# A change to a kernel

A Trainium2 kernel in raw Bass. Each change is traced through the code before it is run; then its result is given, and at the end why.

## The inputs

From the reference program:

~~~python
D_MODEL = 2048
BATCH = 1
SEQ = 256
DEPTH = 1
MIX_WIDTH = D_MODEL
POOL_WIDTH = MIX_WIDTH // 2
POOL_WINDOWS = (2, 4, 8, 16)
POOL_GROUP = POOL_WIDTH // len(POOL_WINDOWS)
ATTN_WIDTH = MIX_WIDTH - POOL_WIDTH
HEAD_DIM = 128
N_HEADS = ATTN_WIDTH // HEAD_DIM
DILATED_PATTERNS = ((128, 1), (512, 4), (2048, 16))
MAX_WINDOW = max(w for w, _ in DILATED_PATTERNS)
Q_BLOCK = 128
IN_WIDTH = POOL_WIDTH + 3 * ATTN_WIDTH
D_FF = 4 * D_MODEL
NORM_EPS = 1e-6
N_BRANCH = 4
BRANCH_WIDTH = 512
EPS = 1e-6
N_MOD = 6
DA_HEADS = 4
DA_QK_DIM = 64
DA_V_DIM = 128
N_BUCKETS = 32
MAX_DISTANCE = 128
ML_HEADS = 4
ML_DIM = 128
ML_CONV = 4
GLA_HEADS = 4
GLA_DK = 64
GLA_DV = 128
GLA_RANK = 16
GLA_TAU = 16.0
CHUNK = 64
S5_CH = 16
S5_GROUPS = BRANCH_WIDTH // S5_CH
S5_STATE = 64
FFN_HIDDEN = -(-(8 * D_MODEL) // (3 * 256)) * 256
DA_QK_W = DA_HEADS * 2 * DA_QK_DIM
DA_V_W = DA_HEADS * DA_V_DIM
ML_W = ML_HEADS * ML_DIM
GLA_K_W = GLA_HEADS * GLA_DK
GLA_V_W = GLA_HEADS * GLA_DV
def setup_inputs(seed=0):
    out = dict(first_inputs(seed))
    for name, value in second_inputs(seed + 1).items():
        if name != "x":
            out[name + "_2"] = value
    return out
def setup_inputs(seed=0):
    import zlib
    import numpy as np
    out = dict(_drawn_inputs(seed))
    spreads = {}
    factors = {'ada_b_2': 3.315,
     'norm_g_2': 7.569,
     'gla_ba_2': 6.012,
     's5_a_re_2': 64.0,
     's5_a_im_2': 64.0,
     's5_log_dt_2': 64.0,
     's5_b_re_2': 64.0,
     's5_b_im_2': 64.0,
     's5_c_re_2': 64.0,
     's5_c_im_2': 64.0,
     's5_glu_b_2': 64.0,
     'b_gate_2': 36.443,
     'rel_bias_2': 7.784}
    for name, (base, spread) in spreads.items():
        noise = np.random.default_rng([zlib.crc32(name.encode()), seed]).standard_normal(out[name].shape)
        drawn = base * np.exp(spread * noise) if base else spread * noise
        out[name] = __import__('jax').numpy.asarray(drawn.astype(out[name].dtype))
    for name, factor in factors.items():
        out[name] = (out[name] * factor).astype(out[name].dtype)
    return out
~~~

## The kernel

This version passes the check below. Parts that the changes do not touch are left out, as marked.

~~~python
from contextlib import ExitStack
import numpy as np
import concourse.bass as bass
from concourse import mybir
F32 = mybir.dt.float32
F32R = mybir.dt.float32r
ALU = mybir.AluOpType
ACT = mybir.ActivationFunctionType
AX_X = mybir.AxisListType.X
P = 128
S = 256
D = 2048
KT = D // P
TT = S // P
EPS = 1e-6
NEG = -1e30
UK = 2
COLS = 512
FT = COLS // P
RAW = 4
LEAD = 4
# ... lines 22 to 24 left out
FFN = 5632
MLP_SUPER = D_FF // COLS
FFN_SUPER = FFN // COLS
R_IN, R_OUT, R_MLP, R_IN2, R_GATE, R_OUT2, R_FFN = 0, 8, 12, 44, 56, 76, 80
H_IN, H_OUT, H_MLP, H_IN2, H_GATE, H_OUT2, H_FFN = 0, 7, 11, 51, 61, 77, 79
def out_evicted(i):
    return H_OUT + i // 2 + 2
OUT_GROUPS = [(0, 0), (1, 0), (0, 1), (1, 1), (2, 0), (2, 1), (3, 0), (3, 1)]
UG = UA // 2
# ... lines 34 to 37 left out
POOL_PAD = max(POOL_WINDOWS)
# ... lines 39 to 41 left out
IN_ORDER = (2, 6, 4, 3, 5, 1, 0, 7)
# ... lines 43 to 60 left out
BR_HEADS = 4
# ... lines 62 to 94 left out
CW = P + S
SMALL_UNITS = 4
SMALL_K = KT // SMALL_UNITS
# ... lines 98 to 114 left out
CONST = {}
# ... lines 116 to 154 left out
    for part, n in enumerate(("s5_b_re_2", "s5_b_im_2")):
# ... lines 156 to 163 left out
    for at, col, n in ((0, COL_GATES, BR_HEADS), (32, COL_GATES + BR_HEADS, BR_HEADS), (64, COL_GLA_A, GLA_RANK)):
# ... lines 165 to 168 left out
    cols = [w[:, in2_col(c):in2_col(c) + COLS].reshape(UA // 2, WIDE_K, P, 2, WIDE_COLS).transpose(3, 0, 2, 1, 4) for c in WIDE]
# ... lines 170 to 172 left out
    cols = [w[:, IN_ORDER[p] * COLS:(IN_ORDER[p] + 1) * COLS].reshape(UA // 2, WIDE_K, P, 2, WIDE_COLS).transpose(3, 0, 2, 1, 4)
            for p in IN_WIDE]
# ... lines 175 to 179 left out
    for qt, (at, keys) in enumerate(((0, P), (P, S))):
# ... lines 181 to 218 left out
def two_blocks(nc, a, consts, columns, x_by_dim, s5_in, s5_blocks, small_in, wide_in1, wide_in2, out):
    ctx = ExitStack()
    def sb(name, shape, dt=F32):
        return ctx.enter_context(nc.sbuf_tensor(name, shape, dt))
    sem = {n: ctx.enter_context(nc.semaphore(n)) for n in SEMS}
    x_in = [ctx.enter_context(nc.semaphore(f"x_in{i}")) for i in range(4)]
    raw_landed = [ctx.enter_context(nc.semaphore(f"raw_landed{i}")) for i in range(RAW)]
    ada_landed = [ctx.enter_context(nc.semaphore(f"ada_landed{i}")) for i in range(ADA_RING)]
    drained = [sem["drained0"], sem["drained1"]]
# ... lines 228 to 232 left out
    hid_hi = sb("hid_hi_part", [P, 2, FT, S], F32R)
    hid_lo = sb("hid_lo_part", [P, 2, FT, S], F32R)
    w_raw = sb("w_raw", [P, RAW, UK, COLS])
# ... lines 236 to 243 left out
    mod_parts = sb("mod_parts", [P, 4, ADA_COLS // QUAD])
    mod_total = sb("mod_total", [QUAD, ADA_COLS // QUAD])
    gains = sb("gains", [P, P])
    gain5, gain6, gain7, gain8 = (gains[:, i * KT:(i + 1) * KT] for i in range(1, 5))
    gain_rows = arena[:, 71, 0:P]
    sums = sb("token_sums", [P, 6, TT, 4])
    tok_var, tok_guess, tok_inv = (sb(n, [P, 8 * TT]) for n in ("tok_var", "tok_guess", "tok_inv"))
    st = sb("st", [P, 2, 16])
    lam = arena[:, 52, :].rearrange("p (a b) -> p a b", a=4)
    lam_prod = arena[:, 53, 0:2 * DA_DIM].rearrange("p (a b) -> p a b", a=2)
    lam_s = sb("lam_s", [P, 8])
    bias_all = sb("bias_table", [P, BR_HEADS])
# ... lines 256 to 261 stand in the diff
    BT = sb("BT", [P, TT, BR_HEADS])
    s5c = [sb(n, [P, 16, S5_CH]) for n in ("s5c_re", "s5c_im")]
    s5pow = [sb(n, [P, 8, 16]) for n in ("s5pow_re", "s5pow_im")]
    s5v = sb("s5v", [P, 16, 16])
    gain_scratch = nc.dram_tensor("gain_scratch", [2, D], F32, kind="Internal")
# ... lines 267 to 272 left out
    def C(name, rows=P, lo=0, n=None):
        at, w = CONST[name]
# ... lines 275 to 278 left out
    def T(t, n=None):
        return arena[:, t, :] if n is None else arena[:, t:t + n, :]
# ... lines 281 to 283 left out
    def held(buf, u):
        return flat(buf[:, u]).rearrange("p (k n) -> p k n", k=UK)
# ... lines 286 to 304 left out
    def span(t, off, n):
        return arena[:, :, :].rearrange("p a b -> p (a b)")[:, t * S + off:t * S + off + n]
    pool_bufs = [span(40, 2 * (POOL_PAD + S) * i, 2 * (POOL_PAD + S)).rearrange("p (a b) -> p a b", a=2) for i in range(2)]
    x_tok = flat(x[:, :, :]).rearrange("p (t d) -> p t d", t=TT)
    def tok(t, n):
        return span(t, 0, TT * n).rearrange("p (t d) -> p t d", t=TT)
    def part(c):
        return slice(c * COLS, (c + 1) * COLS)
# ... lines 313 to 315 left out
    Y_TOK, SCALED_TOK = tok(32, D), tok(0, D)
    MIX_TOK, ACC_TOK, LAST_TOK = tok(0, D), tok(0, D), tok(32, D)
    wide = span(48, 0, D)
# ... lines 319 to 323 left out
    def quad(q):
        return slice(q * QUAD, (q + 1) * QUAD)
    XT = 16
# ... lines 327 to 332 stand in the diff
    SUM_X, SUM_MLP, SUM_MID, SUM_Y, SUM_MIX, SUM_FFN, SUM_POOL, SUM_HEADS = range(8)
    SUM_BRANCH = {1: SUM_POOL, 2: SUM_HEADS}
    def inverse(i, t):
        return tok_inv[:, TT * i + t:TT * i + t + 1]
# ... lines 337 to 349 left out
    def _(sp):
        def load_x(i):
            k0, k1 = X_PIECES[i]
            sp.dma_start(T(XT + k0, k1 - k0), x_by_dim[:, k0:k1]).then_inc(x_in[i], 16)
# ... lines 354 to 356 left out
        def load(R, j, src, cond=True):
            if cond:
                sp.wait_ge(sem["lo_ready"], R * 8 + (j - RAW + 1))
            sp.dma_start(w_raw[:, j % RAW], src).then_inc(raw_landed[j % RAW], 16)
        def load_gate_rows(g):
            sp.wait_ge(sem["gate_bias"], g + 1)
            sp.dma_start(gate_raw, a["b_gate_2"][0][g // 4, part(g % 4)].partition_broadcast(P)).then_inc(sem["gate_rows_in"], 16)
# ... lines 364 to 376 left out
        first = slice(IN_ORDER[0] * COLS, (IN_ORDER[0] + 1) * COLS)
# ... lines 378 to 425 left out
            sp.wait_ge(sem["lo_ready"], in2_before(3, q))
            for k in range(0, SMALL_K, UK):
                sp.dma_start(small(w_raw, q)[:, k:k + UK], small_in[q, :, k:k + UK]).then_inc(raw_landed[q], 16)
        for c, q in IN2_UNITS:
# ... lines 430 to 434 left out
            else:
                col = in2_col(c)
                if (c, q) >= (4, 0):
                    sp.wait_ge(sem["lo_ready"], in2_before(c, q))
# ... lines 439 to 451 left out
        for q in range(2 * UA):
            col = 0 if q < UA else FFN
# ... lines 454 to 464 left out
        R = R_FFN + 2 + 3 * (FFN_SUPER - 3)
        for j in range(6 * UA):
            ada(ADA_LAST, j, G_FFN, ada_cols(G_FFN))
            c, q = FFN_SUPER - 3 + j // (3 * UA), j % (3 * UA)
            if q < 2 * UA:
                col = (c + 1) * COLS + (0 if q < UA else FFN)
                load(R, j, w_ffn_in[q % UA, :, :, col:col + COLS])
            else:
                n, k = (q - 2 * UA) // UB, q % UB
                load(R, j, w_ffn_out[UB * c + k, :, :, n * COLS:(n + 1) * COLS])
# ... lines 475 to 485 stand in the diff
            return nc.tensor.matmul(o, w, r, start=start, stop=stop, skip_group_check=True)
        def unit(R, j, s, hi, lo, k0, first, last, ftiles=FT):
            pe.wait_ge(sem["lo_ready"], R * 8 + (j + 1))
            slot = j % LEAD
            for f in range(ftiles):
                o = SETS[s][f // 2][:, (f % 2) * S:(f % 2 + 1) * S]
                cols = slice(f * P, (f + 1) * P)
                for k in range(UK):
                    mm(o, w_hi[:, slot, k, cols], hi[:, k0 + k], start=first and k == 0 and f % 2 == 0, stop=False)
                    mm(o, w_hi[:, slot, k, cols], lo[:, k0 + k], start=False, stop=False)
                    m = mm(o, w_lo[:, slot, k, cols], hi[:, k0 + k], start=False, stop=last and k == UK - 1)
            m.then_inc(sem["unit_done"], 1)
        def early_unit(j, s, last):
# ... lines 499 to 509 left out
            pe.wait_ge(sem["hi_ready"], R_IN * 8 + (j + 1))
            for k in range(1 if j == 0 else 0, UK):
                high(k)
            pe.wait_ge(sem["lo_ready"], R_IN * 8 + (j + 1))
# ... lines 514 to 519 left out
            pe.wait_ge(sem["lo_ready"], R * 8 + (j + 1))
# ... lines 521 to 528 left out
        def token_half(j, s, t, hi, lo, k0, first, last, keep=0):
# ... lines 530 to 536 left out
        def chunk(R, j0, H, s, hi=hop_hi, lo=hop_lo, nu=UA, ftiles=FT, ready=None, between=None):
# ... lines 538 to 544 left out
        def token_chunk(R, j0, H, s, hi=hop_hi, lo=hop_lo, nu=UA, ready=None, between=None):
# ... lines 546 to 557 left out
                pe.wait_ge(sem["lo_ready"], in2_done(c, q))
# ... lines 559 to 571 left out
                pe.wait_ge(sem["lo_ready"], R_IN * 8 + UA * p + q + 1)
# ... lines 573 to 703 left out
        def down(R, j0, H, s0, par, ready, between=None):
# ... lines 705 to 726 left out
        R, H = R_MLP + 29, H_MLP + 35
# ... lines 728 to 742 left out
        def staggered_chunk(n, R, H, src, between=None):
# ... lines 744 to 749 left out
                        pe.wait_ge(sem["lo_ready"], R * 8 + (q + 1))
# ... lines 751 to 762 left out
        def tiled_down(R, j0, H, hi, lo, before_last=None):
# ... lines 764 to 769 left out
                        pe.wait_ge(sem["lo_ready"], R * 8 + (j0 + q + 1))
# ... lines 771 to 776 left out
                        m.then_inc(sem["half_done"], 1)
# ... lines 778 to 790 left out
            pe.wait_ge(sem["lo_ready"], in2_done(3, q))
# ... lines 792 to 1001 left out
            pe.wait_ge(sem["lo_ready"], R_OUT2 * 8 + (3 * UA + q + 1))
            m = token_half(3 * UA + q, 1, 0, hop_hi, hop_lo, UK * q, False, q == UA - 1)
        m.then_inc(sem["half_done"], 1)
# ... lines 1005 to 1011 left out
        def ffn_step(R, H, at, par, m, between=None):
# ... lines 1013 to 1019 left out
        R, H = R_FFN + 2 + 6 * PAIRS, H_FFN + 1 + 6 * PAIRS
# ... lines 1021 to 1035 left out
    def _(act):
        def copy(o, i, scale=1.0):
            return nc.scalar.activation(o, i, ACT.Copy, scale=scale)
        def split(R, j, first=False, cols=COLS):
# ... lines 1040 to 1042 left out
            copy(w_hi[:, j % LEAD, :, 0:cols], w_raw[:, j % RAW, :, 0:cols]).then_inc(sem["hi_ready"], 1)
        def held_split(R, j):
            act.wait_ge(raw_landed[j % RAW], (R * (8 // RAW) + j // RAW) * 16 + 16)
            copy(held(hid_hi, j), w_raw[:, j % RAW]).then_inc(sem["hi_ready"], 1)
# ... lines 1047 to 1066 left out
            act.wait_ge(sem["tok_var"], k)
            cols = slice(TT * i, TT * (i + n))
            inverse_root(tok_guess[:, cols], tok_var[:, cols]).then_inc(sem["tok_guess"], 1)
        def evict_turned(n, c, banks, scale, bias=None):
# ... lines 1071 to 1080 left out
        def then(ins):
            chained[0] += 1
            ins.then_inc(sem["act_chain"], 1)
            act.wait_ge(sem["act_chain"], chained[0])
        def inverse_root(o, v):
            return nc.scalar.activation(o, v, ACT.Abs_reciprocal_sqrt)
# ... lines 1087 to 1105 left out
                copy(w_hi[:, 0, 1], w_raw[:, 0, 1]).then_inc(sem["hi_ready"], 1)
            else:
                split(R_IN, b, first=b < LEAD)
        def first_mixer(u):
# ... lines 1110 to 1115 left out
                    m.then_inc(sem["tok_sums"], 1)
# ... lines 1117 to 1130 left out
            for h in range(HEADS):
                if u == SCORES_AT[h] + 1:
                    act.wait_ge(sem["a_negmax"], h + 1)
                    e = span(46, CW * (h % 2), CW)
                    for qt, cols in enumerate((slice(0, P), slice(P, CW))):
                        m = nc.scalar.activation(e[:, cols], e[:, cols], ACT.Exp, scale=A_SCALE,
                                                 bias=st[:, h % 2, 2 + qt:3 + qt])
# ... lines 1138 to 1146 left out
            for i, first in enumerate((0, 2)):
                if u == (57, 59)[i]:
                    for g, bank in zip(POOL_ORDER[first:first + 2], ((4, 5), (6, 7))[i]):
                        act.wait_ge(sem["pool_psum"], POOL_ORDER.index(g) + 1)
                        for f in range(2):
                            m = nc.scalar.activation(T(2 * g + f), PS[bank][:, f * S:(f + 1) * S], ACT.Copy,
                                                     scale=vec("pool_scale", 2 * g + f))
# ... lines 1154 to 1220 left out
            copy(hid_hi[:, par], T(HID_T, FT)).then_inc(sem["hid_hi"], 1)
# ... lines 1222 to 1225 left out
            i.then_inc(sem["hid_hi"], 1)
        for j in range(UA):
            split(R_MLP, j + LEAD)
            if j == 0:
                act.wait_ge(drained[1], H_MLP + 1)
                token_square(SUM_MLP, 3, x_tok, 40).then_inc(sem["tok_sums"], 1)
# ... lines 1232 to 1255 left out
        def both_squares():
            act.wait_ge(drained[0], H_IN2)
            act.wait_ge(sem["s_spilled"], 16 * S5_TILES)
            token_square(SUM_MID, 0, x_tok, 16)
            act.wait_ge(sem["half_gained"], 1)
            return token_square(SUM_Y, 0, Y_TOK, 20)
        def half_square(n, t, spare):
# ... lines 1263 to 1276 stand in the diff
            copy(hop_hi[:, 2 * b:2 * b + 2, cols], T(XT + 2 * b, 2)[:, :, cols]).then_inc(sem["hop_hi"], 1)
        def act_rest_pair(n, c, gain, shift):
            act.wait_ge(sem["x_turned"], TURNED[n] + 2 * STAGGER + c - 1)
            act.wait_ge(sem["xT_ready"], KEPT[n] + 2 * STAGGER + 2 * (c - 2))
            for f in range(2):
                k = FT * c + f
                m = nc.scalar.activation(T(XT + k), PS[(4, 6)[c % 2]][:, f * S:(f + 1) * S],
                                         ACT.Identity, scale=gain[:, k:k + 1], bias=mod[:, shift * KT + k:shift * KT + k + 1])
# ... lines 1285 to 1301 left out
        def act_turned_half(n, t, b, gain, shift):
            act.wait_ge(sem["x_turned"], TURNED[n] + STAGGER * t + b + 1)
            act.wait_ge(sem["xT_ready"], KEPT[n] + STAGGER * t + b)
            for k in range(2 * b, 2 * b + 2):
                m = nc.scalar.activation(T(XT + k)[:, t * P:(t + 1) * P], PS[4 + b][:, (k % 2) * P:(k % 2 + 1) * P], ACT.Identity,
                                         scale=gain[:, k:k + 1], bias=mod[:, shift * KT + k:shift * KT + k + 1])
# ... lines 1308 to 1314 left out
        half_square(3, 0, 8).then_inc(sem["tok_sums"], 1)
# ... lines 1316 to 1324 left out
        half_square(3, 1, 28).then_inc(sem["tok_sums"], 1)
# ... lines 1326 to 1332 left out
        def projection_unit(c, q):
            ahead = in2_ahead(c, q)
            slot = ahead[1] % LEAD
            at = UA * ahead[0] + ahead[1] + (UA - LEAD if ahead[0] == 3 else 0)
# ... lines 1337 to 1339 left out
                copy(small(w_hi, slot), small(w_raw, slot)).then_inc(sem["hi_ready"], 2)
            else:
                copy(w_hi[:, slot], w_raw[:, slot]).then_inc(sem["hi_ready"], 1)
# ... lines 1343 to 1371 left out
        for h in range(BR_HEADS):
            c = 4 + h
            for q in range(UA):
                projection_unit(c, q)
                wide_lo(c, q)
                if q in (1, 2):
# ... lines 1378 to 1380 left out
                    for qt, cols in enumerate((slice(0, P), slice(P, CW))):
                        i = nc.scalar.activation(e[:, cols], e[:, cols], ACT.Exp, bias=st[:, 0, 2 * m + qt:2 * m + qt + 1],
                                                 accum_out=st[:, 1, 2 * m + qt:2 * m + qt + 1])
# ... lines 1384 to 1489 left out
        def last_steps(u):
# ... lines 1491 to 1495 left out
            if u == 2:
                act.wait_ge(sem["s_glu_psum"], 1)
                for f in range(4):
                    m = nc.scalar.activation(T(28 + f), PS[4 + f // 2][:, (f % 2) * S:(f % 2 + 1) * S], ACT.Sigmoid,
                                             bias=vec("s5_glu_b_2", f))
                m.then_inc(sem["s_glu"], 1)
        for i in range(4):
            source = (0, 4, 0, 24)[i]
            for j in range(40):
                split(R_GATE + 5 * i, j + LEAD)
                if j == (4 if i == 3 else 0):
# ... lines 1507 to 1509 left out
                    copy(hid_hi[:, 0], T(source, FT)).then_inc(sem["op_hi"], 1)
# ... lines 1511 to 1540 left out
                    copy(hop_hi[:, UK * b:UK * b + UK], T(16 + UK * b, UK)).then_inc(sem["merged_hi"], 1)
        def mix_square(c, t, junk):
# ... lines 1543 to 1551 stand in the diff
                act.wait_ge(sem["merged_turned"], 4)
                for b in range(2):
                    copy(hop_hi[:, 12 + 2 * b:14 + 2 * b], halves(PS[5 + b][:])).then_inc(sem["merged_hi"], 1)
            if j % UA == UA - 1:
                c = j // UA
                for t in range(TT):
                    m = mix_square(c, t, span(24, t * COLS, COLS))
                m.then_inc(sem["mix_read"], 1)
# ... lines 1560 to 1577 stand in the diff
        hi_half(7, 0, 1)
# ... lines 1579 to 1591 stand in the diff
            hi_half(7, 1, b + 1)
        def product_hi(par, m):
            act.wait_ge(sem["hid_turned"], m + MLP_SUPER)
            copy(hid_hi[:, par], T(PROD_T, FT)).then_inc(sem["hid_hi"], 1)
# ... lines 1596 to 1616 left out
        R, m = R_FFN + 2 + 6 * PAIRS, 2 * PAIRS + MLP_SUPER
# ... lines 1618 to 1628 left out
        inverse_root(tok_guess[:, TT * SUM_MID:TT * SUM_MID + 1], tok_var[:, TT * SUM_MID:TT * SUM_MID + 1])
        for j in range(UA - LEAD):
            split(R + 6, j + LEAD)
        for c in range(2):
            act.wait_ge(drained[c], R_END_H)
            token_square(SUM_FFN, c, ACC_TOK, (24, 28)[c])
        def final_square(n, t, spare):
            act.wait_ge(sem["half_added"], 4 + 2 * t + n - 2 + 1)
# ... lines 1637 to 1645 stand in the diff
        steps = [0]
        def then(ins):
            steps[0] += 1
            ins.then_inc(sem["dve_chain"], 1)
            dve.wait_ge(sem["dve_chain"], steps[0])
        def stt(o, i0, scalar, i1, op0, op1, **k):
            return V.scalar_tensor_tensor(o, i0, scalar, i1, op0, op1, **k)
        def split(R, j, cols=COLS):
            dve.wait_ge(sem["hi_ready"], R * 8 + (j + 1))
            V.tensor_tensor(w_lo[:, j % LEAD, :, 0:cols], w_raw[:, j % RAW, :, 0:cols],
                            w_hi[:, j % LEAD, :, 0:cols].bitcast(F32), ALU.subtract).then_inc(sem["lo_ready"], 1)
# ... lines 1657 to 1662 stand in the diff
            dve.wait_ge(sem["unit_done"], R * 8 + (j + 1))
            for t in range(TT):
                m = V.tensor_tensor(at[:, t, part(c)], SETS[s][t][:], at[:, t, part(c)], ALU.add)
            m.then_inc(drained[s], 1)
        def newton(o, v, guess):
# ... lines 1668 to 1673 stand in the diff
            then(V.reduce_sum(v, sums[:, i], axis=AX_X))
            V.tensor_scalar(v, v, 1.0 / D, EPS, ALU.mult, ALU.add).then_inc(sem["tok_var"], 1)
        def token_inverse(k, i, n=1):
            cols = slice(TT * i, TT * (i + n))
            dve.wait_ge(sem["tok_guess"], k)
            then(newton(tok_inv[:, cols], tok_var[:, cols], tok_guess[:, cols]))
        def branch_lo(first, n, name):
            for k in range(first, first + n):
                i = HOP[1] + (k + BRANCH_TILES // 2) % BRANCH_TILES if k < BRANCH_TILES else HOP[2] + k - BRANCH_TILES
                dve.wait_ge(sem["hop_hi"], i + 1)
                stt(hop_lo[:, k], T(k), vec(name, k % BRANCH_TILES), hop_hi[:, k].bitcast(F32),
                    ALU.mult, ALU.subtract).then_inc(sem["hop_ready"], 1)
# ... lines 1686 to 1692 left out
        def add_branch(i):
            c, half = OUT_GROUPS[i]
# ... lines 1695 to 1699 left out
        def lo_pair(n, b):
            dve.wait_ge(sem["hop_hi"], HOP[n] + 2 * (b + 1))
            V.tensor_tensor(hop_lo[:, 2 * b:2 * b + 2], T(XT + 2 * b, 2), hop_hi[:, 2 * b:2 * b + 2].bitcast(F32),
                            ALU.subtract).then_inc(sem["hop_ready"], 2)
# ... lines 1704 to 1706 left out
        V.memset(bias_all[:], 1.0).then_inc(sem["dve_chain"], 1)
        steps[0] += 1
        dve.wait_ge(sem["dve_chain"], 1)
# ... lines 1710 to 1766 left out
        def first_mixer(u):
            for h in range(HEADS):
# ... lines 1769 to 1780 left out
                if u == SCORES_AT[h] + 2:
                    dve.wait_ge(sem["a_exp"], h + 1)
                    for qt, cols in enumerate(QT):
                        m = stt(s[:, cols], s[:, cols], 1.0, C("count")[:, cols], ALU.mult, ALU.mult,
                                accum_out=stat[:, 4 + qt:5 + qt])
# ... lines 1786 to 1790 left out
        def pool_end(g):
            dve.wait_ge(sem["pool_summed"], POOL_ORDER.index(g) + 1)
            u, total = T(2 * g, 2), pool_bufs[POOL_BUFS[g][-1]]
            scale = C("poolfix", lo=g * POOL_PAD, n=POOL_PAD).unsqueeze(1).to_broadcast([P, 2, POOL_PAD])
# ... lines 1795 to 1890 left out
                token_variance(1, SUM_X, sem["tok_sums"], 1)
# ... lines 1892 to 1932 left out
            dve.wait_ge(sem["hid_hi"], m + 1)
# ... lines 1934 to 1948 left out
                token_variance(2, SUM_MLP, sem["tok_sums"], 2)
# ... lines 1950 to 1956 left out
            dve.wait_ge(sem["hid_hi"], m + 1)
# ... lines 1958 to 1992 left out
        def lo_half(n, t, b):
            cols = slice(t * P, (t + 1) * P)
            dve.wait_ge(sem["hop_hi"], HOP[n] + STAGGER * t + b + 1)
            V.tensor_tensor(hop_lo[:, 2 * b:2 * b + 2, cols], T(XT + 2 * b, 2)[:, :, cols],
                            hop_hi[:, 2 * b:2 * b + 2, cols].bitcast(F32), ALU.subtract).then_inc(sem["hop_ready"], 1)
# ... lines 1998 to 2017 left out
        def last_part(n, t):
            k = 2 * t + n - 2
            if t == 0:
                dve.wait_ge(sem["half_done"], n - 1)
            else:
                dve.wait_ge(sem["unit_done"], (R_MLP + 29) * 8 + 20 + UB * (n - 1))
            V.tensor_tensor(x_tok[:, t, part(n)], SETS[n % 2][t][:], x_tok[:, t, part(n)], ALU.add).then_inc(sem["half_added"], 1)
            dve.wait_ge(sem["half_added"], k + 1)
# ... lines 2026 to 2051 stand in the diff
        split(R_IN2, 1)
        lo_half(5, 0, 1)
        last_part(3, 1)
# ... lines 2055 to 2062 stand in the diff
        mid_scaled(0, part(2))
        turned_half(5, 1, 1, gain5, 0)
# ... lines 2065 to 2067 left out
        turned_half(5, 1, 3, gain5, 0)
        lo_half(5, 1, 2)
# ... lines 2070 to 2075 stand in the diff
            dve.wait_ge(sem["hi_ready"], in2_done(*ahead))
            if ahead[0] == 3:
                V.tensor_tensor(small(w_lo, slot), small(w_raw, slot), small(w_hi, slot).bitcast(F32),
                                ALU.subtract).then_inc(sem["lo_ready"], 2)
            else:
                V.tensor_tensor(w_lo[:, slot], w_raw[:, slot], w_hi[:, slot].bitcast(F32), ALU.subtract).then_inc(sem["lo_ready"], 1)
# ... lines 2082 to 2178 left out
        def mlstm_scores(h):
# ... lines 2180 to 2182 left out
            for qt, cols in enumerate(QT):
                m = stt(e[:, cols], PS[5][:, cols], ML_SCALE, e[:, cols], ALU.mult, ALU.mult,
                        accum_out=st[:, 1, 4 + qt:5 + qt])
# ... lines 2186 to 2357 left out
        for i in range(4):
            R, H = R_GATE + 5 * i, H_GATE + 4 * i
            source = (0, 4, 0, 24)[i]
            for j in range(40):
# ... lines 2362 to 2364 left out
                if j == (5 if i == 3 else 1):
                    dve.wait_ge(sem["op_hi"], i + 1)
                    V.tensor_tensor(hid_lo[:, 0], T(source, FT), hid_hi[:, 0].bitcast(F32),
                                    ALU.subtract).then_inc(sem["hid_ready"], 1)
# ... lines 2369 to 2383 left out
                if i == 3 and 0 <= b < 6:
                    dve.wait_ge(sem["merged_hi"], b + 1)
                    V.tensor_tensor(hop_lo[:, UK * b:UK * b + UK], T(16 + UK * b, UK), hop_hi[:, UK * b:UK * b + UK].bitcast(F32),
# ... lines 2387 to 2404 stand in the diff
        for j in range(4 * UA - LEAD):
            split(R_OUT2, j + LEAD)
            if j == 3:
                dve.wait_ge(sem["merged_hi"], UA)
                for b in range(2):
                    V.tensor_tensor(hop_lo[:, 12 + 2 * b:14 + 2 * b], halves(PS[5 + b][:]),
                                    hop_hi[:, 12 + 2 * b:14 + 2 * b].bitcast(F32), ALU.subtract).then_inc(sem["merged_ready"], 1)
# ... lines 2412 to 2416 left out
            if j == 26:
                dve.wait_ge(sem["mod_ready"], G_FFN)
                then(stt(gain7, mod[:, 4 * KT:5 * KT], 1.0, vec("norm_g_2", 2 * KT, KT), ALU.add, ALU.mult))
            if j % UA == UA - 1:
                c = j // UA
                dve.wait_ge(sem["wide_in"], 32)
                dve.wait_ge(sem["mix_read"], c + 1)
                for t in range(TT):
                    m = gained_mix(c, t)
# ... lines 2426 to 2461 stand in the diff
        turned_half(7, 1, 1, gain7, 3)
        lo_half(7, 1, 0)
# ... lines 2464 to 2481 left out
        def product_lo(par, m):
            dve.wait_ge(sem["hid_hi"], m + 1)
            V.tensor_tensor(hid_lo[:, par], T(PROD_T, FT), hid_hi[:, par].bitcast(F32), ALU.subtract).then_inc(sem["hid_ready"], 1)
# ... lines 2485 to 2509 left out
        R, H, m0 = R_FFN + 2 + 6 * PAIRS, H_FFN + 1 + 6 * PAIRS, MLP_SUPER + 2 * PAIRS
        for j in range(48):
# ... lines 2512 to 2523 left out
            down_ends(R, j, 24 * par + 16, 0, ACC_TOK)
# ... lines 2525 to 2533 left out
        R = R + 6
        def final_gain(n, t):
# ... lines 2536 to 2544 stand in the diff
            if j == 2:
                dve.wait_ge(sem["wide_in"], 48)
                final_gains(0)
        def final_part(n, t):
            k = 2 * t + n - 2
            if t == 0:
                dve.wait_ge(sem["half_done"], 3 + n - 1)
            else:
                dve.wait_ge(sem["unit_done"], R * 8 + LEAD + UB * (n - 1))
# ... lines 2554 to 2580 stand in the diff
        steps = [0]
        def then(ins):
            steps[0] += 1
            ins.then_inc(sem["pool_chain"], 1)
            pool.wait_ge(sem["pool_chain"], steps[0])
# ... lines 2586 to 2588 left out
        pool.wait_ge(sem["lo_ready"], 12)
# ... lines 2590 to 2594 left out
        at = 0
# ... lines 2596 to 2639 left out
            pool.wait_ge(sem["lo_ready"], R_MLP * 8 + u + LEAD + 1)
# ... lines 2641 to 2662 left out
        for t in range(S5_TILES):
            first = UA + 6 * UA * t
# ... lines 2665 to 2680 left out
        at = [[383, P], [P * 384, BR_HEADS]]
        bias = span(28, 0, BR_HEADS * CW).rearrange("p (h j) -> p h j", h=BR_HEADS)
# ... lines 2683 to 2725 left out
            outputs_back(t)
        pool.wait_ge(sem["x_parked"], 16)
# ... lines 2728 to 2734 stand in the diff
        pool.dma_start(wide, gain_scratch[1].partition_broadcast(P)).then_inc(sem["wide_in"], 16)
    ctx.close()
# ... lines 2737 to 2763 left out
~~~

## The check

Each version is built for the chip and then run in the instruction-level simulator with its race detector on. The run must end, and the outputs must be finite and agree with the reference within bounds. A version can fail by a data race, a semaphore race, a deadlock, NaN or inf, wrong values, a read of memory that it has not written, or a refusal by the build. The simulator fills memory that was never written with NaN and refuses most reads of bytes that still belong to an earlier tile. The race detector takes semaphore waits and drains, with what follows from them, as order. Queue order serves between TensorE's matmuls and transposes, except in the row-tile case below; on another engine it does not order a compute instruction's write after an earlier compute instruction's read, whatever the distance. It also counts as data races, when nothing orders them, two engines on one PSUM bank and 32-partition quadrant, reads included; two matmuls from different row tiles of one tiling mode into one bank and quadrant; and two Pool instructions in which different Q7 cores both read or both write the same 16 partitions, the cores being counted from each operand's start partition. A wait on an engine's compute instruction covers its earlier compute instructions. Most reads of SBUF or PSUM bytes last written under another tensor's name are refused, padding included.

## Change 1, to the kernel above

~~~diff
--- before.py
+++ after.py
@@ -256,6 +256,7 @@
     BROWS = slice(64, 64 + N_BUCKETS + 1)
     bias_table = bias_all[BROWS, :]
     gate_b = sb("gate_b", [BR_HEADS, 2])
+    row_junk = sb("row_junk", [P, 16])
     row_store = sb("row_store", [P, 2, S])
     gate_rows = row_store[0:BR_HEADS]
     gla_a, wa2 = (row_store[64:64 + GLA_RANK, i, :] for i in range(2))
@@ -327,6 +328,9 @@
     HALF_D = D // 2
     def half(h):
         return slice(h * HALF_D, (h + 1) * HALF_D)
+    ROW_SCALE = -4.0 / D
+    ROW_ADDS = 5
+    RESULTS = ((0, part(0)), (0, part(1)), (0, half(1)), (1, half(0)), (1, part(2)), (1, part(3)))
     IN2_TILE = (8, 0, 4, None, 12, 16, 20, 24, 28, 32, 36, 40)
     STAGGER = LEAD
     MIX_COL, NEXT_COL = (8, 1), (0, 9)
@@ -475,11 +479,10 @@
         for n in range(4):
             for k in range(UB):
                 load(R_FFN + 3 * FFN_SUPER - 1, UB * n + k, w_ffn_out[UB * (FFN_SUPER - 1) + k, :, :, n * COLS:(n + 1) * COLS])
-        for t in range(TT):
-            for c in range(4):
-                sp.wait_ge(sem["res_ready"], 4 + 4 * t + c + 1)
-                sp.dma_start(out[0, t * P:(t + 1) * P, part(c)], LAST_TOK[:, t, part(c)]).then_inc(sem["stored"], 16)
-        sp.wait_ge(sem["stored"], 16 * 8)
+        for n, (t, cols) in enumerate(RESULTS):
+            sp.wait_ge(sem["res_ready"], ROW_ADDS + n + 1)
+            sp.dma_start(out[0, t * P:(t + 1) * P, cols], LAST_TOK[:, t, cols]).then_inc(sem["stored"], 16)
+        sp.wait_ge(sem["stored"], 16 * len(RESULTS))
     @block.tensor
     def _(pe):
         def mm(o, w, r, start=True, stop=True):
@@ -1263,14 +1266,21 @@
             k = 2 * t + n - 2
             cols = part(n)
             act.wait_ge(sem["half_added"], k + 1)
-            nc.scalar.activation(span(spare, 0, COLS), x_tok[:, t, cols], ACT.Square, accum_out=sums[:, SUM_MID, t, n:n + 1])
+            m = nc.scalar.activation(span(spare, 0, COLS), x_tok[:, t, cols], ACT.Square, accum_out=sums[:, SUM_MID, t, n:n + 1])
+            if n == 3:
+                m.then_inc(sem["tok_sums"], 1)
             act.wait_ge(sem["half_gained"], 2 + k + 1)
             return nc.scalar.activation(span(spare + 2, 0, COLS), Y_TOK[:, t, cols], ACT.Square,
                                         accum_out=sums[:, SUM_Y, t, n:n + 1])
+        def root_of_last(col, last):
+            nc.scalar.activation(tok_guess[:, col:col + 1], last, ACT.Abs_reciprocal_sqrt, scale=ROW_SCALE,
+                                 bias=tok_var[:, col:col + 1]).then_inc(sem["tok_guess"], 1)
         def pair_guess(k, t):
+            act.wait_ge(sem["tok_sums"], 4 + 2 * t)
             act.wait_ge(sem["tok_var"], k)
-            cols = slice(TT * SUM_MID + t, TT * SUM_Y + t + 1, TT)
-            inverse_root(tok_guess[:, cols], tok_var[:, cols]).then_inc(sem["tok_guess"], 1)
+            root_of_last( TT * SUM_Y + t, sums[:, SUM_Y, t, 3:4])
+            mid = slice(TT * SUM_MID + t, TT * SUM_MID + t + 1)
+            inverse_root(tok_guess[:, mid], tok_var[:, mid]).then_inc(sem["tok_guess"], 1)
         def hi_half(n, t, b):
             cols = slice(t * P, (t + 1) * P)
             act.wait_ge(sem["xT_ready"], KEPT[n] + STAGGER * t + b + 1)
@@ -1543,9 +1553,12 @@
             return nc.scalar.activation(junk, SETS[c % 2][t][:], ACT.Square, accum_out=sums[:, SUM_MIX, t, c:c + 1])
         def row_square(t, h, spare):
             return nc.scalar.activation(span(spare, 0, HALF_D), x_tok[:, t, half(h)], ACT.Square, accum_out=sums[:, SUM_X, t, h:h + 1])
-        def row_guess(k, col, n=1):
+        def row_front(col, first, n, at):
+            nc.scalar.activation(row_junk[:, at:at + n], first, ACT.Copy, scale=ROW_SCALE, bias=-4 * EPS / n,
+                                 accum_out=tok_var[:, col:col + 1]).then_inc(sem["tok_var"], 1)
+        def row_guess(k, col, last):
             act.wait_ge(sem["tok_var"], k)
-            inverse_root(tok_guess[:, col:col + n], tok_var[:, col:col + n]).then_inc(sem["tok_guess"], 1)
+            root_of_last(col, last)
         for j in range(4 * UA - LEAD):
             split(R_OUT2, j + LEAD)
             if j == 2:
@@ -1560,18 +1573,27 @@
         for j in range(HELD[7]):
             held_split(R_FFN, j)
         inverse_root(tok_guess[:, TT * SUM_MID:TT * SUM_MID + 1], tok_var[:, TT * SUM_MID:TT * SUM_MID + 1])
+        act.wait_ge(sem["mix_read"], 3)
+        for t in range(TT):
+            row_front(MIX_COL[t], sums[:, SUM_MIX, t, 0:3], 3, 3 * t)
         act.wait_ge(sem["half_done"], 3)
         mix_square(3, 0, span(67, 0, COLS)).then_inc(sem["mix_read"], 1)
-        row_guess(5, MIX_COL[0])
+        act.wait_ge(sem["mix_read"], 4)
+        row_guess(5, MIX_COL[0], sums[:, SUM_MIX, 0, 3:4])
         act.wait_ge(sem["res_ready"], 1)
         row_square(0, 0, 59)
         act.wait_ge(sem["res_ready"], 2)
         nc.scalar.activation(span(64, 0, COLS), x_tok[:, 0, part(2)], ACT.Square,
                              accum_out=sums[:, SUM_X, 0, 1:2]).then_inc(sem["tok_sums"], 1)
-        row_guess(6, NEXT_COL[0])
+        act.wait_ge(sem["res_ready"], 3)
+        nc.scalar.activation(span(66, 0, S), x_tok[:, 0, D - S:D], ACT.Square,
+                             accum_out=sums[:, SUM_X, 0, 3:4]).then_inc(sem["tok_sums"], 1)
+        act.wait_ge(sem["tok_sums"], 8)
+        row_guess(7, NEXT_COL[0], sums[:, SUM_X, 0, 3:4])
         act.wait_ge(sem["unit_done"], R_FFN * 8)
         mix_square(3, 1, span(69, 0, COLS)).then_inc(sem["mix_read"], 1)
-        row_guess(7, MIX_COL[1])
+        act.wait_ge(sem["mix_read"], 5)
+        row_guess(6, MIX_COL[1], sums[:, SUM_MIX, 1, 3:4])
         act_turned_half(7, 0, 0, gain7, 3)
         hi_half(7, 0, 0)
         act_turned_half(7, 0, 1, gain7, 3)
@@ -1579,13 +1601,16 @@
         act_turned_half(7, 0, 2, gain7, 3)
         hi_half(7, 0, 2)
         split(R_FFN, 2)
-        act.wait_ge(sem["res_ready"], 3)
-        row_square(1, 0, 24)
+        act.wait_ge(sem["res_ready"], 4)
+        row_square(1, 0, 24).then_inc(sem["tok_sums"], 1)
         hi_half(7, 0, 3)
-        act.wait_ge(sem["res_ready"], 4)
+        act.wait_ge(sem["tok_sums"], 9)
+        row_front(NEXT_COL[1], sums[:, SUM_X, 1, 0:1], 1, 6)
+        act.wait_ge(sem["res_ready"], 5)
         row_square(1, 1, 28).then_inc(sem["tok_sums"], 1)
+        act.wait_ge(sem["tok_sums"], 10)
+        row_guess(8, NEXT_COL[1], sums[:, SUM_X, 1, 1:2])
         split(R_FFN, 3)
-        row_guess(8, NEXT_COL[1])
         for b in (0, 2):
             act_turned_half(7, 1, b, gain7, 3)
             hi_half(7, 1, b)
@@ -1637,9 +1662,12 @@
             return nc.scalar.activation(span(spare, 0, COLS), ACC_TOK[:, t, part(n)], ACT.Square,
                                         accum_out=sums[:, SUM_FFN, t, n:n + 1])
         for t in range(TT):
-            final_square(2, t, 56 + 4 * t)
+            final_square(2, t, 56 + 4 * t).then_inc(sem["tok_sums"], 1)
+            act.wait_ge(sem["tok_sums"], 11 + 2 * t)
+            row_front(TT * SUM_FFN + t, sums[:, SUM_FFN, t, 0:3], 3, 7 + 3 * t)
             final_square(3, t, 58 + 4 * t).then_inc(sem["tok_sums"], 1)
-            row_guess(9 + t, TT * SUM_FFN + t)
+            act.wait_ge(sem["tok_sums"], 12 + 2 * t)
+            row_guess(9 + t, TT * SUM_FFN + t, sums[:, SUM_FFN, t, 3:4])
     @block.vector
     def _(dve):
         V = nc.vector
@@ -1657,6 +1685,10 @@
         def held_split(R, j):
             dve.wait_ge(sem["hi_ready"], R * 8 + (j + 1))
             V.tensor_tensor(held(hid_lo, j), w_raw[:, j % RAW], held(hid_hi, j).bitcast(F32), ALU.subtract).then_inc(sem["lo_ready"], 1)
+        def held_piece(R, j, k):
+            dve.wait_ge(sem["hi_ready"], R * 8 + (j + 1))
+            return V.tensor_tensor(held(hid_lo, j)[:, k, :], w_raw[:, j % RAW, k, :], held(hid_hi, j)[:, k, :].bitcast(F32),
+                                   ALU.subtract)
         def halves(ap):
             return ap.rearrange("p (a b) -> p a b", a=2)
         def add_tokens(R, j, s, at, c):
@@ -1668,6 +1700,13 @@
             then(stt(v, v, -0.5, guess, ALU.mult, ALU.mult))
             then(V.tensor_tensor(v, v, guess, ALU.mult))
             return stt(o, v, 1.5, guess, ALU.add, ALU.mult)
+        def row_var(col, last):
+            then(stt(tok_inv[:, col:col + 1], last, ROW_SCALE, tok_var[:, col:col + 1], ALU.mult, ALU.add))
+        def row_inverse(k, col):
+            var, inv, half_root = (a[:, col:col + 1] for a in (tok_var, tok_inv, tok_guess))
+            dve.wait_ge(sem["tok_guess"], k)
+            then(stt(var, inv, half_root, half_root, ALU.mult, ALU.mult))
+            then(stt(inv, var, 3.0, half_root, ALU.add, ALU.mult))
         def token_variance(k, i, sig, count):
             dve.wait_ge(sig, count)
             v = tok_var[:, TT * i:TT * (i + 1)]
@@ -2026,26 +2065,33 @@
             gained(t, n).then_inc(sem["half_gained"], 1)
             if t == 1:
                 dve.sem_inc(drained[n % 2], 1)
-        def pair_variance(k, t):
+        def pair_front(t):
             mid, both = (tok_var[:, TT * i + t:TT * i + t + 1] for i in (SUM_MID, SUM_Y))
-            dve.wait_ge(sem["tok_sums"], k)
+            dve.wait_ge(sem["tok_sums"], 3 + 2 * t)
             V.reduce_sum(mid, sums[:, SUM_MID, t], axis=AX_X)
-            then(V.reduce_sum(both, sums[:, SUM_Y, t], axis=AX_X))
-            V.tensor_scalar(both, both, 1.0 / D, None, ALU.mult)
+            then(V.reduce_sum(both, sums[:, SUM_Y, t, 0:3], axis=AX_X))
+            V.tensor_scalar(both, both, ROW_SCALE, None, ALU.mult)
             then(V.tensor_scalar(mid, mid, 1.0 / D, EPS, ALU.mult, ALU.add))
-            stt(both, mid, EPS, both, ALU.mult, ALU.add).then_inc(sem["tok_var"], 1)
-        def pair_inverse(k, t):
-            cols = slice(TT * SUM_MID + t, TT * SUM_Y + t + 1, TT)
-            dve.wait_ge(sem["tok_guess"], k)
+            m = stt(both, mid, -4 * EPS, both, ALU.mult, ALU.add)
+            m.then_inc(sem["tok_var"], 1)
+        def pair_inverse(t):
+            dve.wait_ge(sem["tok_var"], 3 + t)
+            dve.wait_ge(sem["tok_sums"], 4 + 2 * t)
+            row_var(TT * SUM_Y + t, sums[:, SUM_Y, t, 3:4])
+            row_inverse(3 + 2 * t, TT * SUM_Y + t)
+        def mid_inverses():
+            cols = slice(TT * SUM_MID, TT * SUM_MID + TT)
+            dve.wait_ge(sem["tok_guess"], 6)
             then(newton(tok_inv[:, cols], tok_var[:, cols], tok_guess[:, cols]))
         def mid_scaled(t, cols):
             return V.tensor_scalar(SCALED_TOK[:, t, cols], Y_TOK[:, t, cols], inverse(SUM_Y, t), None, ALU.mult)
         last_part(2, 0)
         last_part(3, 0)
-        held_split(R_IN2, 0)
-        pair_variance(3, 0)
-        pair_inverse(3, 0)
+        held_piece(R_IN2, 0, 0)
+        pair_front(0)
+        pair_inverse(0)
         mid_scaled(0, half(0)).then_inc(sem["rows_ready"], 1)
+        held_piece(R_IN2, 0, 1).then_inc(sem["lo_ready"], 1)
         last_part(2, 1)
         turned_half(5, 0, 1, gain5, 0)
         lo_half(5, 0, 0)
@@ -2055,8 +2101,8 @@
         split(R_IN2, 2)
         lo_half(5, 0, 2)
         turned_half(5, 0, 3, gain5, 0)
-        pair_variance(4, 1)
-        pair_inverse(4, 1)
+        pair_front(1)
+        pair_inverse(1)
         mid_scaled(1, half(0)).then_inc(sem["rows_ready"], 1)
         lo_half(5, 0, 3)
         split(R_IN2, 3)
@@ -2070,6 +2116,7 @@
         lo_half(5, 1, 3)
         mid_scaled(0, part(3))
         mid_scaled(1, part(3)).then_inc(sem["rows_ready"], 1)
+        mid_inverses()
         def projection_unit(c, q):
             ahead = in2_ahead(c, q)
             slot = ahead[1] % LEAD
@@ -2387,18 +2434,9 @@
                                     ALU.subtract).then_inc(sem["merged_ready"], 1)
         def gained_mix(c, t):
             return V.tensor_tensor(MIX_TOK[:, t, part(c)], SETS[c % 2][t][:], wide[:, part(c)], ALU.mult)
-        def row_variance(col, i, t, n):
-            v = tok_var[:, col:col + 1]
-            then(V.reduce_sum(v, sums[:, i, t, 0:n], axis=AX_X))
-            return V.tensor_scalar(v, v, 1.0 / D, EPS, ALU.mult, ALU.add)
-        def row_inverse(k, col, n=1):
-            dve.wait_ge(sem["tok_guess"], k)
-            cols = slice(col, col + n)
-            then(newton(tok_inv[:, cols], tok_var[:, cols], tok_guess[:, cols]))
-        def add_mix(t, h):
+        def add_mix(t, cols):
             col = MIX_COL[t]
-            stt(x_tok[:, t, half(h)], MIX_TOK[:, t, half(h)], tok_inv[:, col:col + 1], x_tok[:, t, half(h)],
-                ALU.mult, ALU.add).then_inc(sem["res_ready"], 1)
+            return stt(x_tok[:, t, cols], MIX_TOK[:, t, cols], tok_inv[:, col:col + 1], x_tok[:, t, cols], ALU.mult, ALU.add)
         def scaled(t, cols):
             col = NEXT_COL[t]
             return V.tensor_scalar(Y_TOK[:, t, cols], x_tok[:, t, cols], tok_inv[:, col:col + 1], None, ALU.mult)
@@ -2426,36 +2464,45 @@
                 m.then_inc(drained[c % 2], 1)
         for j in range(HELD[7]):
             held_split(R_FFN, j)
+        dve.wait_ge(sem["tok_var"], 5)
+        dve.wait_ge(sem["mix_read"], 4)
+        row_var(MIX_COL[0], sums[:, SUM_MIX, 0, 3:4])
         dve.wait_ge(sem["x_back"], 16)
-        dve.wait_ge(sem["mix_read"], 4)
-        row_variance(MIX_COL[0], SUM_MIX, 0, 4).then_inc(sem["tok_var"], 1)
+        row_inverse(7, MIX_COL[0])
+        add_mix(0, half(0)).then_inc(sem["res_ready"], 1)
+        add_mix(0, part(2)).then_inc(sem["res_ready"], 1)
         then(gained_mix(3, 0))
-        row_inverse(5, MIX_COL[0])
-        add_mix(0, 0)
-        add_mix(0, 1)
-        dve.wait_ge(sem["res_ready"], 2)
-        then(stt(span(66, 0, COLS), x_tok[:, 0, part(3)], 1.0, x_tok[:, 0, part(3)], ALU.mult, ALU.mult,
-                 accum_out=sums[:, SUM_X, 0, 2:3]))
-        dve.wait_ge(sem["tok_sums"], 5)
-        row_variance(NEXT_COL[0], SUM_X, 0, 3).then_inc(sem["tok_var"], 1)
-        row_inverse(6, NEXT_COL[0])
+        add_mix(0, part(3)).then_inc(sem["res_ready"], 1)
+        dve.wait_ge(sem["res_ready"], 3)
+        own = slice(part(3).start, D - S)
+        then(stt(T(63), x_tok[:, 0, own], 1.0, x_tok[:, 0, own], ALU.mult, ALU.mult, accum_out=sums[:, SUM_X, 0, 2:3]))
+        dve.wait_ge(sem["tok_sums"], 7)
+        v = tok_var[:, NEXT_COL[0]:NEXT_COL[0] + 1]
+        then(V.reduce_sum(v, sums[:, SUM_X, 0, 0:3], axis=AX_X))
+        V.tensor_scalar(v, v, ROW_SCALE, -4 * EPS, ALU.mult, ALU.add).then_inc(sem["tok_var"], 1)
+        dve.wait_ge(sem["tok_var"], 7)
+        dve.wait_ge(sem["tok_sums"], 8)
+        row_var(NEXT_COL[0], sums[:, SUM_X, 0, 3:4])
+        row_inverse(8, NEXT_COL[0])
         scaled(0, half(0)).then_inc(sem["rows_ready"], 1)
         dve.wait_ge(sem["mix_read"], 5)
-        row_variance(MIX_COL[1], SUM_MIX, 1, 4).then_inc(sem["tok_var"], 1)
+        row_var(MIX_COL[1], sums[:, SUM_MIX, 1, 3:4])
         gained_mix(3, 1).then_inc(drained[1], 1)
-        row_inverse(7, MIX_COL[1])
+        row_inverse(9, MIX_COL[1])
+        dve.wait_ge(drained[1], H_OUT2 + 3)
+        add_mix(1, part(0))
         lo_half(7, 0, 0)
-        dve.wait_ge(drained[1], H_OUT2 + 3)
-        add_mix(1, 0)
+        add_mix(1, part(1)).then_inc(sem["res_ready"], 1)
         lo_half(7, 0, 1)
-        add_mix(1, 1)
+        add_mix(1, half(1)).then_inc(sem["res_ready"], 1)
         lo_half(7, 0, 2)
         turned_half(7, 0, 3, gain7, 3)
         split(R_FFN, 2)
         lo_half(7, 0, 3)
-        dve.wait_ge(sem["tok_sums"], 6)
-        row_variance(NEXT_COL[1], SUM_X, 1, 2).then_inc(sem["tok_var"], 1)
-        row_inverse(8, NEXT_COL[1])
+        dve.wait_ge(sem["tok_var"], 8)
+        dve.wait_ge(sem["tok_sums"], 10)
+        row_var(NEXT_COL[1], sums[:, SUM_X, 1, 1:2])
+        row_inverse(10, NEXT_COL[1])
         scaled(1, half(0)).then_inc(sem["rows_ready"], 1)
         split(R_FFN, 3)
         scaled(0, part(2))
@@ -2536,9 +2583,8 @@
             return V.tensor_tensor(LAST_TOK[:, t, part(n)], ACC_TOK[:, t, part(n)], wide[:, part(n)], ALU.mult)
         def final_gains(n):
             dve.wait_ge(drained[n], R_END_H)
-            for t in range(TT):
-                m = final_gain(n, t)
-            then(m)
+            gain = wide[:, part(n)].rearrange("p (a c) -> p a c", a=1).to_broadcast([P, TT, COLS])
+            then(V.tensor_tensor(LAST_TOK[:, :, part(n)], ACC_TOK[:, :, part(n)], gain, ALU.mult))
         for j in range(UA - LEAD):
             down_ends(R, j, 0, 0, ACC_TOK)
             split(R, j + LEAD)
@@ -2554,27 +2600,26 @@
             V.tensor_tensor(ACC_TOK[:, t, part(n)], SETS[n % 2][t][:], ACC_TOK[:, t, part(n)], ALU.add).then_inc(sem["half_added"], 1)
             dve.wait_ge(sem["half_added"], 4 + k + 1)
             then(final_gain(n, t))
-        def result(t, c):
-            stt(LAST_TOK[:, t, part(c)], LAST_TOK[:, t, part(c)], inverse(SUM_FFN, t), x_tok[:, t, part(c)],
+        def result(t, cols):
+            stt(LAST_TOK[:, t, cols], LAST_TOK[:, t, cols], inverse(SUM_FFN, t), x_tok[:, t, cols],
                 ALU.mult, ALU.add).then_inc(sem["res_ready"], 1)
-        cols = [TT * SUM_FFN + t for t in range(TT)]
+        def final_inverse(t):
+            col = TT * SUM_FFN + t
+            dve.wait_ge(sem["tok_var"], 9 + t)
+            dve.wait_ge(sem["tok_sums"], 12 + 2 * t)
+            row_var(col, sums[:, SUM_FFN, t, 3:4])
+            row_inverse(11 + t, col)
         final_part(2, 0)
         final_gains(1)
         final_part(3, 0)
-        dve.wait_ge(sem["tok_sums"], 7)
-        row_variance(cols[0], SUM_FFN, 0, 4).then_inc(sem["tok_var"], 1)
-        row_inverse(9, cols[0])
+        final_inverse(0)
         final_part(2, 1)
-        result(0, 0)
-        result(0, 1)
+        result(*RESULTS[0])
+        result(*RESULTS[1])
         final_part(3, 1)
-        dve.wait_ge(sem["tok_sums"], 8)
-        row_variance(cols[1], SUM_FFN, 1, 4).then_inc(sem["tok_var"], 1)
-        result(0, 2)
-        row_inverse(10, cols[1])
-        result(0, 3)
-        for c in range(4):
-            result(1, c)
+        final_inverse(1)
+        for t, cols in RESULTS[2:]:
+            result(t, cols)
     @block.gpsimd
     def _(pool):
         G = nc.gpsimd
@@ -2728,7 +2773,7 @@
         pool.wait_ge(sem["merged_ready"], UA)
         pool.dma_start(x[:], x_scratch[:]).then_inc(sem["x_back"], 16)
         pool.dma_start(wide, gain_scratch[0].partition_broadcast(P)).then_inc(sem["wide_in"], 16)
-        pool.wait_ge(sem["res_ready"], 4)
+        pool.wait_ge(sem["res_ready"], ROW_ADDS)
         pool.wait_ge(sem["hop_ready"], HOP[7] + KT)
         G.memset(T(0, KT), 0.0).then_inc(sem["cleared"], 1)
         gain_out(1)
~~~

### Trace

1. Hunks in diff order.
- a. New SBUF `row_junk` [P,16].
- b. Constants `ROW_SCALE = -4/D`, `ROW_ADDS = 5`, `RESULTS` (six pieces).
- c. SP stores six pieces on `res_ready` 6..11, `stored` 96.
- d. ACT `half_square` adds a `tok_sums` increment at n==3; new `root_of_last`; `pair_guess` gives two `tok_guess` increments.
- e. ACT `row_front` (Copy with float bias, `accum_out` into `tok_var`); new `row_guess`.
- f, g, h. ACT mix, next and final sections: new waits on `mix_read`, `tok_sums`, `tok_var`, `res_ready`; junk `span(66,0,S)`.
- i. DVE `held_piece`, `row_var`, `row_inverse`.
- j. DVE `pair_front`, `pair_inverse`, `mid_inverses`.
- k. DVE `add_mix` by columns; mix section reordered; junk `T(63)`.
- l. `final_gains` broadcast; `final_inverse`; results by `RESULTS`.
- m. Pool waits `res_ready` 5.

2. Arithmetic. With V = sum/D + EPS, the front holds -4·(partial/D + EPS); `row_front` adds bias -4EPS/n over n elements, total -4EPS. `root_of_last` gives h = 1/sqrt|-4V| = g/2. `row_inverse`: var = -4V·h² = -V·g², inv = (3 - V·g²)·g/2, which is the Newton step. For the pair, both = -4EPS·mid - 4·sumY/D, matching the old EPS·mid + sumY/D. The algebra holds.

3. `tok_sums` count, all from ACT: 1, 2 as before; t=0 mid square 3, Y square 4 (caller's increment at n=3); t=1: 5, 6; `span(64)` 7; `span(66)` 8; `row_square(1,0)` 9; `row_square(1,1)` 10; final 11, 12, 13, 14. `pair_front` waits 3+2t, which covers the Y squares for n=0..2 issued earlier on ACT. `pair_inverse` waits 4+2t; final waits 12+2t. All constants agree.

4. `tok_guess`: 1, 2; pair t=0: 3 (Y), 4 (mid); t=1: 5, 6; mix0 7, next0 8, mix1 9, next1 10, final 11, 12. DVE waits 3+2t, 6, 7, 8, 9, 10, 11+t. Matching.

5. `tok_var` now has two writers: DVE 1–4, ACT 5, 6 (`row_front` mix), DVE 7, ACT 8, 9, 10. Can different increments meet one wait? Value 5: ACT's first `row_front` against DVE's 4: ACT earlier waited `tok_var` 4 in `pair_guess`. DVE's 7 against ACT's 6: DVE waits `mix_read` 4, raised by `mix_square(3,0)`, issued after both `row_front`s, so the wait covers them. ACT's 8 follows `row_guess(7, ...)`. 9 and 10 come from ACT alone. Every wait has one meaning.

6. `res_ready`: DVE gives 1 (half 0), 2 (part 2), 3 (part 3), 4 (t=1 parts 0 and 1, the wait covering the unsignalled `add_mix(1, part(0))`), 5 (half 1), then 6..11. ACT's `span(66)` square reads columns 1792:2048 after 3; DVE's `own` is 1536:1792. `RESULTS` tiles both rows fully. PE's waits on `res_ready`, if any, are left out.

7. `row_inverse` writes `var` (`tok_var[col]`), which ACT reads as bias: the wait on `tok_guess` k covers that read. It also follows DVE's read in `row_var`, closed by `then`. `row_var` writes `tok_inv[col]`; column 8 is `TT*SUM_MIX`, column 0 is SUM_X t=0, read long before on chained DVE work. For mix1, `row_var` reads `tok_var[1]` from `row_front` 6, covered by `mix_read` 5. ACT's `row_front` writes `tok_var[1]` and `[8]` after long DVE-to-ACT chains through `lo_ready`-style waits; the old DVE users lie far earlier. Closed.

8. ACT same-engine reads of accumulators. `row_front` mix waits `mix_read` 3: the loop runs j = 0..4·UA-LEAD-1 = 27, with increments at j = 7, 15, 23, so 3 is reached. `row_guess` waits `mix_read` 4, 5 and `tok_sums` 8, 10, 12+2t. Final `row_front` reads `sums[SUM_FFN,t,0:3]` after `tok_sums` 11+2t, covering the `token_square` calls. `row_junk` slices 0:3, 3:6, 6:7, 7:10, 10:13 are disjoint and inside 16.

9. Warm-up line `inverse_root(tok_guess[SUM_MID col 4], tok_var[col 4])` on ACT writes `tok_guess[4]`, which `mid_inverses` reads, and reads `tok_var[4]`, which newton writes. `mid_inverses` sits before the DVE projection units, whose `lo_ready` increments pass through SP and `raw_landed` to later ACT splits. Ordered. Readers of `inverse(SUM_MID, t)` are left out; a reader placed before the delayed `mid_inverses` cannot be seen.

10. Junk regions. Is ACT's `span(66,0,S)` ordered against its neighbours? It covers tile 66 only; `span(64,0,COLS)` covers 64–65, `span(67,...)` 67–68, `row_square(0,0,59)` covers 59–62 (1024 elements), DVE's `T(63)` tile 63. Disjoint. `wide` is tiles 48–55. Earlier users of tile 63 are left out. Old DVE junk over 66–67 is gone.

11. Mix t=0 on DVE. `add_mix(0, half(0))` reads `MIX_TOK` parts 0–1 and `add_mix(0, part(2))` reads part 2, written by `gained_mix` in the loop; the `then` call in `row_var` covers them. `x_back` wait precedes. `gained_mix(3,0)` reads PSUM `SETS[1][0]` after `mix_read` 4, so ACT's read of that bank is complete. `add_mix(0, part(3))` follows `then`. `gained_mix(3,1)` follows `mix_read` 5; `drained[1]` wait kept.

12. Deadlock test on the mix section. ACT: guess 7 needs only its own work; DVE then gives res 1–3; ACT gives sums 7, 8; DVE gives var 7; ACT guess 8; `unit_done`, mix_read 5, guess 9; DVE res 4, 5. ACT: `act.wait res 4`, `hi_half(7,0,3)` needs DVE's `turned_half(7,0,3)`, which follows res 5 and `lo_half(7,0,2)`, needing ACT's `hi_half(7,0,2)`, issued earlier. DVE's `split(R_FFN,2)`, `lo_half(7,0,3)`, then var 8, sums 10, guess 10: ACT supplies all before `split(R_FFN,3)`. No cycle.

13. `held_piece` delays `lo_ready` for unit 0 until after `pair_inverse(0)`. That needs ACT's `tok_sums` 4 and `pair_guess`, which depend on DVE `half_added`, `half_gained`, `tok_var` 3, all earlier. In the old order `pair_variance` already came before further splits. The increment on k=1 covers k=0. The ACT lines between are left out.

14. `pair_front` hazards: `mid` reduce covered by the next `then`; `both` scale covered by the following `then`. `pair_inverse` waits `tok_var` 3+t before reading. ACT reading `tok_var[mid]` waits k. Closed.

15. Final section. `final_inverse(1)` now precedes `result(0, half(1))`; `final_gain(3,0)` is chained by `then`. `result(1, half(0))` reads `final_gains` output, chained. The broadcast operand has a zero step in a later dim and stays in the partition. All three operands start at partition 0.

16. Legality. `row_front` uses Copy with immediate scale, immediate bias and an accumulator output. The Trainium skill's "ScalarE activation tables" page states that bias and scale as immediates and the accumulator work whichever table is read, and warns that Copy gets special operand handling in the compiler back end; it does not say that this form is refused.

17. Weighing. No printed line yields a race, a miscount or a cycle. The riskiest new access is ACT's `row_front` write of `tok_var` with a shared `tok_var` counter, closed by `dve.wait_ge(sem["mix_read"], 4)` before DVE's increment to 7. Residual risk lies in the Copy form and in unprinted lines. The forecast is a pass.

Verdict before the run: it passes the check (chance of passing: 66 in 100).

### Result

The version passed the check. It also gave the right result on a Trainium2 chip.

## Why change 1 passed

A near version failed with a data race:

~~~text
PsumBankConflict: PSUM bank conflict (core 0): Activation READ(ps2) and the earlier DVE READ(ps2) both use PSUM bank 2, partitions 0-31, and nothing orders them: the earlier instruction is DVE instruction #1894 and engine Activation is only synchronized with DVE instructions through #1891.
Prior Instruction I-16853 : DVE TensorTensor wait:S[half_done]>=3 out=[dt.float32@arena_set+1536:[[18432, 128], [1, 512]]] in=[dt.float32@ps2_set:[[512, 128], [1, 512]], dt.float32@arena_set+13824:[[18432, 128], [1, 512]]] op=AluOpType.mult  update:S[dve_chain]++1
[cut]
~~~

From that version to this one (the hunks that bear on the fault; 5 others are left out):

~~~diff
--- before.py
+++ after.py
@@ -2462,6 +2465,4 @@
         for j in range(HELD[7]):
             held_split(R_FFN, j)
-        dve.wait_ge(sem["half_done"], 3)
-        then(gained_mix(3, 0))
         dve.wait_ge(sem["tok_var"], 5)
         dve.wait_ge(sem["mix_read"], 4)
@@ -2470,16 +2471,17 @@
         row_inverse(7, MIX_COL[0])
         add_mix(0, half(0)).then_inc(sem["res_ready"], 1)
-        add_mix(0, half(1)).then_inc(sem["res_ready"], 1)
-        dve.wait_ge(sem["res_ready"], 2)
-        own = slice(HALF_D + LONG_SQUARE, D)
-        then(stt(span(63, 0, HALF_D - LONG_SQUARE), x_tok[:, 0, own], 1.0, x_tok[:, 0, own], ALU.mult, ALU.mult,
-                 accum_out=sums[:, SUM_X, 0, 1:2]))
+        add_mix(0, part(2)).then_inc(sem["res_ready"], 1)
+        then(gained_mix(3, 0))
+        add_mix(0, part(3)).then_inc(sem["res_ready"], 1)
+        dve.wait_ge(sem["res_ready"], 3)
+        own = slice(part(3).start, D - S)
+        then(stt(T(63), x_tok[:, 0, own], 1.0, x_tok[:, 0, own], ALU.mult, ALU.mult, accum_out=sums[:, SUM_X, 0, 2:3]))
         dve.wait_ge(sem["tok_sums"], 7)
         v = tok_var[:, NEXT_COL[0]:NEXT_COL[0] + 1]
-        then(V.reduce_sum(v, sums[:, SUM_X, 0, 0:2], axis=AX_X))
+        then(V.reduce_sum(v, sums[:, SUM_X, 0, 0:3], axis=AX_X))
         V.tensor_scalar(v, v, ROW_SCALE, -4 * EPS, ALU.mult, ALU.add).then_inc(sem["tok_var"], 1)
         dve.wait_ge(sem["tok_var"], 7)
         dve.wait_ge(sem["tok_sums"], 8)
-        row_var(NEXT_COL[0], sums[:, SUM_X, 0, 2:3])
+        row_var(NEXT_COL[0], sums[:, SUM_X, 0, 3:4])
         row_inverse(8, NEXT_COL[0])
         scaled(0, half(0)).then_inc(sem["rows_ready"], 1)
~~~

The tightest place is the PSUM tile `SETS[c % 2][t]` for c = 3, t = 0. ScalarE reads it in `mix_square(3, 0, span(67, 0, COLS))` and VectorE reads it in `gained_mix(3, 0)`. The check counts two engines on one PSUM bank and quadrant as a race, reads included. The Trainium skill's page "PSUM — Partial Sum Buffer" agrees: on trn2 a ScalarE read with a VectorE read raises `PSUM_COLLISION` and can return wrong data.

The near version ran `dve.wait_ge(sem["half_done"], 3)` and then `then(gained_mix(3, 0))` ahead of the `mix_read` wait. ScalarE's square also waits only on `half_done` 3, so one TensorE increment released both readers. The message's prior instruction fits: a DVE TensorTensor mult with `wait:S[half_done]>=3`, reading `ps2`. Its output offset 1536 is `part(3)` of `MIX_TOK`, and 13824 = 48·256 + 1536 is `wide[:, part(3)]`. The Activation reader is not printed; it is likely `mix_square(3, 0, ...)`.

In this version `then(gained_mix(3, 0))` follows `dve.wait_ge(sem["mix_read"], 4)`. The loop raises `mix_read` at j = 7, 15 and 23, so 4 is the completion of that square, which itself came after `half_done` 3. The kernel before the change had the same wait ahead of the same call. `gained_mix(3, 1)` is held the same way by `mix_read` 5.

The trace in hindsight. Step 11 decided it, placing `gained_mix(3,0)` after `mix_read` 4. Step 17 named that wait but ranked the `tok_var` counter riskiest; the near run failed on the PSUM bank.

Step 3 is not false in "covers the Y squares for n=0..2", but it rests on left-out lines: the n=1 square and the calls of `half_square` for n=2 are not printed. Step 12 is wrong that guess 7 needs only ScalarE's own work: the square it reads waits on TensorE's `half_done` 3. Step 3's count of 4 assumes the old increment at n=3, t=0 stays, as printed.

Steps 7, 9, 10 and 13 rested on left-out lines. The pass settles step 16: Copy with a float bias and `accum_out` built and ran correctly on the chip. It also settles the delayed `mid_inverses` in step 9.

To carry over. When a VectorE read of a PSUM tile is moved in a section where ScalarE reads the same bank, check that it still follows a wait on ScalarE's completion (here `mix_read`). Both engines waiting on the same TensorE semaphore does not order them, even though both only read.
